# A change to a kernel

A Trainium2 kernel in Tile for eight cores. Each change is traced through the code before it is run; then its result is given, and at the end why.

## The inputs

From the reference program:

~~~python
D_MODEL = 1024
BATCH = 1
SEQ = 1024
DEPTH = 1
DEC_BATCH = 1
DEC_SEQ = 512
PAST_LEN = 128
D_FF = 2816
N_HEADS_A = 8
N_KV_A = 2
HEAD_DIM_A = 64
GROUP_A = N_HEADS_A // N_KV_A
WINDOW = 128
BLOCK = 128
N_HEADS_B = 8
Q_LORA = 256
KV_LORA = 128
NOPE_B = 64
ROPE_B = 32
QK_DIM_B = NOPE_B + ROPE_B
V_DIM_B = 64
ROPE_THETA = 10000.0
EPS = 1e-6
A_Q = N_HEADS_A * HEAD_DIM_A
A_KV = N_KV_A * HEAD_DIM_A
IN_WIDTH = A_Q + 2 * A_KV + Q_LORA + KV_LORA + ROPE_B
MIX_WIDTH = N_HEADS_A * HEAD_DIM_A + N_HEADS_B * V_DIM_B
N_MOD = 9
kernel_name = "hymba_swa_mla_macaron_adaln_encoder"
_drawn_inputs = setup_float32
def setup_float32(seed: int = 0) -> dict:
    key = jax.random.key(0)
    ks = jax.random.split(key, 32)
    f32 = jnp.float32
    def nrm(k, shape, std):
        return jax.random.normal(k, shape, f32) * std
    def gain(k, dim):
        return 1.0 + 0.02 * jax.random.normal(k, (DEPTH, dim), f32)
    L = DEPTH
    return {
        "x_prompt": nrm(ks[0], (BATCH, SEQ, D_MODEL), 1.0),
        "x_sample": nrm(ks[1], (DEC_BATCH, DEC_SEQ, D_MODEL), 1.0),
        "c_prompt": nrm(ks[2], (BATCH, D_MODEL), 1.0),
        "c_sample": nrm(ks[3], (DEC_BATCH, D_MODEL), 1.0),
        "ada_w": nrm(ks[4], (L, D_MODEL, N_MOD * D_MODEL), D_MODEL ** -0.5),
        "ada_b": nrm(ks[5], (L, N_MOD * D_MODEL), 0.02),
        "ffn1_norm": gain(ks[6], D_MODEL),
        "ffn1_wg": nrm(ks[7], (L, D_MODEL, D_FF), D_MODEL ** -0.5),
        "ffn1_wu": nrm(ks[8], (L, D_MODEL, D_FF), D_MODEL ** -0.5),
        "ffn1_wd": nrm(ks[9], (L, D_FF, D_MODEL), D_FF ** -0.5),
        "mix_norm": gain(ks[10], D_MODEL),
        "w_in": nrm(ks[11], (L, D_MODEL, IN_WIDTH), D_MODEL ** -0.5),
        "swa_q_norm": gain(ks[12], HEAD_DIM_A),
        "swa_k_norm": gain(ks[13], HEAD_DIM_A),
        "swa_sink": nrm(ks[14], (L, N_HEADS_A), 0.5),
        "mla_q_lora_norm": gain(ks[15], Q_LORA),
        "mla_w_uq": nrm(ks[16], (L, Q_LORA, N_HEADS_B * QK_DIM_B), Q_LORA ** -0.5),
        "mla_kv_lora_norm": gain(ks[17], KV_LORA),
        "mla_w_ukv": nrm(ks[18], (L, KV_LORA, N_HEADS_B * (NOPE_B + V_DIM_B)), KV_LORA ** -0.5),
        "mla_q_norm": gain(ks[19], QK_DIM_B),
        "mla_k_norm": gain(ks[20], QK_DIM_B),
        "w_out": nrm(ks[21], (L, MIX_WIDTH, D_MODEL), MIX_WIDTH ** -0.5),
        "ffn2_norm": gain(ks[22], D_MODEL),
        "ffn2_wg": nrm(ks[23], (L, D_MODEL, D_FF), D_MODEL ** -0.5),
        "ffn2_wu": nrm(ks[24], (L, D_MODEL, D_FF), D_MODEL ** -0.5),
        "ffn2_wd": nrm(ks[25], (L, D_FF, D_MODEL), D_FF ** -0.5),
        "final_norm": gain(ks[26], D_MODEL),
    }
def setup_float32(seed=0):
    import zlib
    import numpy as np
    out = dict(_drawn_inputs(seed))
    spreads = {}
    factors = {'ffn1_norm': 6.682,
     'mix_norm': 8.0,
     'swa_q_norm': 8.0,
     'swa_k_norm': 8.0,
     'swa_sink': 8.0,
     'mla_q_lora_norm': 8.0,
     'mla_kv_lora_norm': 8.0,
     'mla_q_norm': 8.0,
     'mla_k_norm': 8.0,
     'ffn2_norm': 7.522,
     'final_norm': 2.823}
    for name, (base, spread) in spreads.items():
        noise = np.random.default_rng([zlib.crc32(name.encode()), seed]).standard_normal(out[name].shape)
        drawn = base * np.exp(spread * noise) if base else spread * noise
        out[name] = __import__('jax').numpy.asarray(drawn.astype(out[name].dtype))
    for name, factor in factors.items():
        out[name] = (out[name] * factor).astype(out[name].dtype)
    return out
def setup_inputs():
    return {k: jnp.asarray(v).astype(jnp.bfloat16) for k, v in setup_float32(0).items()}
~~~

## The kernel

This version passes the check below. Parts that the changes do not touch are left out, as marked.

~~~python
from contextlib import ExitStack
import numpy as np
import ml_dtypes
from concourse import mybir
import concourse.bass as bass
from concourse.libnrt import PhysicalAddress
from concourse.replica_groups import logical_to_physical_core_id
from concourse.kernels.custom_comms.operand import get_peer_info
BF = mybir.dt.bfloat16
F32 = mybir.dt.float32
H = mybir.dt.float16
AF = mybir.ActivationFunctionType
OP = mybir.AluOpType
AX = mybir.AxisListType
SET_LE = "natural_log_exp_and_others"
SET_SI = "silu_and_others"
EPS = 1e-6
AMP = 16.0
def input_shard_spec():
    m = ("core_a", "core_b", "hbm")
    return {"x_prompt": (None, m, None), "x_sample": (None, m, None)}
def _const_tables():
    eye = np.eye(128)
    def rot(n, d):
        r = np.zeros((128, 128))
        for b in range(n):
            for i in range(d // 2):
                r[b * d + i + d // 2, b * d + i] = -1
                r[b * d + i, b * d + i + d // 2] = 1
        return r
# ... lines 31 to 42 left out
    trig = np.zeros((8, 128, 4, 192))
# ... lines 44 to 50 left out
        trig[p] = np.stack([np.cos(a1), np.sin(a1), np.cos(a2), np.sin(a2)], axis=1)
# ... lines 52 to 58 left out
def kernel(tc, ins, outs):
    nc = tc.nc
    ALL = [list(range(8))]
# ... lines 62 to 65 left out
    W = {k: ins[k][0] for k in ("ada_w", "ffn1_wg", "ffn1_wu", "ffn1_wd", "w_in", "mla_w_uq", "mla_w_ukv",
                                "w_out", "ffn2_wg", "ffn2_wu", "ffn2_wd")}
    with tc.sbuf_pool(name="one", bufs=1) as pool, \
            tc.sbuf_pool(name="wf", bufs=3) as wpool, \
            tc.sbuf_pool(name="act", bufs=2) as apool:
        PS = {}
        stk = {}
        def psum_phase(nb, nsm):
            if "s" in stk:
                stk.pop("s").close()
            if nb + nsm == 0:
                return
            es = ExitStack()
            PS["sm"] = es.enter_context(tc.psum_pool(name="psm", bufs=nsm, reuse_waits="tile"))
            if nb:
                PS["big"] = es.enter_context(tc.psum_pool(name="pb", bufs=nb, reuse_waits="tile"))
            stk["s"] = es
        psum_phase(2, 4)
        def big(dtype=F32):
            return PS["big"].tile([128, 1024], F32, name="big", tag="big")
        def small():
            return PS["sm"].tile([128, 512], F32, name="sm", tag="sm")
        def smallh(dtype):
            return PS["sm"].tile([128, 1024], dtype, name="smh", tag="sm")
        pid = nc.sync.partition_id()
        def tab(name):
            tc.stamp_issue_order_token(tc.keep_in_program_order(nc.scalar.preload_act_table_set(name)).ins, "acttab")
        strict = [True]
        def act(out, in_, func, **kw):
            i = nc.scalar.activation(out, in_, func, **kw)
            if strict[0] and func in (AF.Ln, AF.Exp, AF.Silu):
                tc.stamp_issue_order_token(i.ins, "acttab")
            return i
        def after(ins_, dep):
            tc.add_manual_dep(ins_.ins, dep.ins.name, mybir.DependencyInfo(
                mybir.DependencyClass.Sync, mybir.DependencyReason.DATA))
        crow = pool.tile([16, 128], BF, name="crow")
# ... lines 103 to 105 left out
        cst = pool.tile([128, 1760], H, name="cst")
        nc.scalar.dma_start(out=cst[:, 0:128], in_=cst_d[:, 0:128])
        ada1 = wpool.tile([128, 8, 256], BF, name="ada1", tag="wg")
        nc.sync.dma_start(out=ada1[:], in_=W["ada_w"][:, bass.ds(pid * 256, 256)].rearrange("(c p) f -> p c f", p=128))
        xA = pool.tile([128, 1536], BF, name="xA", tag="ks")[:, 0:1024]
        xB = pool.tile([128, 1040], BF, name="xB", tag="vs")[0:64, 0:1024]
        nc.scalar.dma_start(out=xA, in_=ins["x_prompt"][0])
        nc.scalar.dma_start(out=xB, in_=ins["x_sample"][0])
        prow0 = pool.tile([8, 128], BF, name="prow0")
        nc.scalar.dma_start(out=prow0[:], in_=ins["ffn1_norm"][0].rearrange("(k p) -> k p", p=128))
        adab = pool.tile([2, 1152], BF, name="adab")
        nc.sync.dma_start(out=adab[:, 0:256], in_=ins["ada_b"][0, bass.ds(pid * 256, 256)].partition_broadcast(2))
        prow = pool.tile([48, 128], BF, name="prow")
        sinkb = pool.tile([128, 8], BF, name="sinkb")
# ... lines 120 to 124 left out
        ONES = cst[:, 512:640]
        SEL = cst[:, 640:1024].rearrange("p (h m) -> p h m", h=4)
        BO32 = cst[:, 1408:1536]
        EH = cst[:, 1536:1760]
        PLC = cst[:, 1024:1408].rearrange("p (h m) -> p h m", h=4)
        identb = pool.tile([128, 128], BF, name="identb")
        nc.vector.tensor_copy(identb[:], ident)
        cb = pool.tile([128, 4], F32, name="cb")
# ... lines 133 to 136 left out
        sc = pool.tile([128, 16], H, name="sc")
# ... lines 138 to 143 left out
        m1 = pool.tile([2, 256], H, name="m1")
        m1_done = nc.vector.tensor_tensor(m1[:], pm1[0:2, 0:256], adab[:, 0:256], OP.add)
        G1t = pool.tile([128, 8, 8, 192], H, name="G1t", tag="T2")
# ... lines 147 to 151 left out
        par = pool.tile([128, 48], F32, name="par")
# ... lines 153 to 155 left out
        sinkB = pool.tile([128, 4], BF, name="sinkB")
        def late_params(gatei):
            def d(**kw):
                after(nc.gpsimd.dma_start(**kw), gatei)
# ... lines 160 to 174 left out
        def late_params2():
            pp = smallh(BF)
            after(nc.tensor.transpose(pp[:, 0:48], prow[:], identb[0:48, 0:48]), mm_last[0])
            nc.vector.tensor_copy(par[:, 8:48], pp[:, 8:48])
            nc.vector.memset(par[64:96, 37:38], 1.0)
            after(nc.vector.tensor_copy(sinkB[0:64, :], sinkb[0:64, 0:4]), mm_last[0])
            after(nc.vector.tensor_copy(sinkB[64:128, :], sinkb[64:128, 4:8]), mm_last[0])
        MpA = pool.tile([128, 8, 97], H, name="MpA")
        MpB = pool.tile([128, 4, 97], H, name="MpB")
        nc.gpsimd.memset(MpA[:], 0.0)
        nc.gpsimd.memset(MpB[:], 0.0)
        xres = pool.tile([128, 8, 192], F32, name="xres")
        hbuf = pool.tile([128, 8, 256], H, name="hbuf")
        xn_t = pool.tile([128, 4096], H, name="xn_t", tag="T5")
        xnA = xn_t[:, 0:1024]
        xnB = xn_t[0:64, 1024:2048]
        sq = pool.tile([128, 1536], BF, name="sqd", tag="sq3")
        st = pool.tile([128, 8], F32, name="st")
# ... lines 193 to 203 left out
        mods = pool.tile([128, 72, 2], F32, name="mods")
        Am = pool.tile([128, 3, 8, 2], F32, name="Am")
        id2 = cst[0:2, 0:2]
        def expand(G, k0, n):
            pmx = small()
            for k in range(n):
                nc.tensor.matmul(pmx[:, 2 * k:2 * k + 2], G[:, k * 128:k * 128 + 128], id2, start=True, stop=True)
            return nc.vector.tensor_copy(mods[:, k0:k0 + n, :], pmx[:, 0:2 * n].rearrange("p (k s) -> p k s", s=2))
        ag1_done = expand(G1.rearrange("p r f -> p (r f)"), 0, 16)
        def make_A(i):
            nc.vector.scalar_tensor_tensor(Am[:, i], mods[:, 24 * i + 8:24 * i + 16, :], 1.0,
                                           par[:, 8 * i:8 * i + 8].unsqueeze(2).to_broadcast([128, 8, 2]), OP.add, OP.mult)
# ... lines 216 to 230 left out
        gate = pool.tile([128, 3, 8, 2], F32, name="gate")
        mm_last = [None]
        CORD = (0, 2, 4, 6, 1, 3, 5, 7)
        q_done = [None]
        def ffn(wgn, wun, wdn, gi, pre, hook, evac):
# ... lines 236 to 240 left out
            for g in range(11):
                tg = wpool.tile([128, 8, 256], BF, name="wg", tag="wg")
                tu = wpool.tile([128, 8, 256], BF, name="wu", tag="wu")
                td = wpool.tile([128, 2, 1024], BF, name="wd", tag="wd")
# ... lines 245 to 254 left out
                for j in range(2):
# ... lines 256 to 260 left out
                    s = apool.tile([128, 192], F32, name="s", tag="s")
                    act(s[:], pg[:, 0:192], AF.Silu)
                    a = apool.tile([128, 192], H, name="a", tag="a", bufs=4)
# ... lines 264 to 273 left out
            if gi == 2:
                for s_, (lo, hi) in enumerate(((0, 128), (128, 192))):
                    for i, (td, j, a) in enumerate(late):
                        for c in CORD:
                            nc.tensor.matmul(acc[c][:, lo:hi], td[:, j, c * 128:c * 128 + 128], a[:, lo:hi], start=False, stop=(i == 3), skip_group_check=True)
                    evac(s_, lo, hi, acc)
                return
            for i, (td, j, a) in enumerate(late[0:3]):
                for c in range(8):
                    nc.tensor.matmul(acc[c], td[:, j, c * 128:c * 128 + 128], a[:], start=False, stop=False, skip_group_check=True)
            td, j, a = late[3]
            for c in CORD:
                nc.tensor.matmul(acc[c], td[:, j, c * 128:c * 128 + 128], a[:], start=False, stop=True, skip_group_check=True)
            for n, c in enumerate(CORD):
                evac(c, acc[c], gi, n)
        def residual(c, src, gi, n):
            nc.vector.scalar_tensor_tensor(xres[:, c, 0:128], src[:, 0:128], gate[:, gi, c, 0:1], xres[:, c, 0:128], OP.mult, OP.add)
            if n % 2:
                nc.vector.scalar_tensor_tensor(xres[:, c, 128:192], src[:, 128:192], gate[:, gi, c, 1:2], xres[:, c, 128:192], OP.mult, OP.add)
            else:
                t = apool.tile([128, 64], F32, name="rt", tag="rt", bufs=3)
                act(t[:], src[:, 128:192], AF.Copy, scale=gate[:, gi, c, 1:2])
                nc.gpsimd.tensor_tensor(xres[:, c, 128:192], xres[:, c, 128:192], t[:], OP.add)
        def square(out, c, n):
            if n in (1, 3, 5):
                nc.gpsimd.tensor_tensor(out, xres[:, c], xres[:, c], OP.mult)
            else:
                act(out, xres[:, c], AF.Square)
        sqt = {}
        def resid_sq(c, src, gi, n):
            residual(c, src, gi, n)
            if n == 0:
                sqt["sq"] = pool.tile([128, 1536], BF, name="sqx", tag="sq3")[:].rearrange("p (c f) -> p c f", c=8)
                sqt["p"] = small()
            square(sqt["sq"][:, c], c, n)
            nc.tensor.matmul(sqt["p"][:, 0:192], ONES, sqt["sq"][:, c], start=(n == 0), stop=(n == 7))
        def rstd_of():
            p = sqt["p"]
            r = pool.tile([128, 192], F32, name="rstd", tag="rstd")
            act(r[:], p[:, 0:192], AF.Ln, scale=1.0 / 1024, bias=cb[:, 0:1])
            act(r[:], r[:], AF.Exp, scale=-0.5)
            return r
        def modnorm(i):
            r = rstd_of()
            for c in range(8):
                t = apool.tile([128, 192], H, name="mt", tag="mt", bufs=4)
                eng = nc.gpsimd if c in (3, 6) else nc.vector
                eng.tensor_tensor(t[:], xres[:, c], r[:], OP.mult)
                for s, (lo, hi) in enumerate(((0, 128), (128, 192))):
                    if c % 2:
                        nc.vector.tensor_scalar(hbuf[:, c, lo:hi], t[:, lo:hi], Am[:, i, c, s:s + 1], mods[:, 24 * i + c, s:s + 1], OP.mult, OP.add)
                    else:
                        act(hbuf[:, c, lo:hi], t[:, lo:hi], AF.Identity, scale=Am[:, i, c, s:s + 1], bias=mods[:, 24 * i + c, s:s + 1])
        wmix = {}
        trig = pool.tile([128, 4, 192], H, name="trig")
        mask = pool.tile([128, 704], BF, name="mask")
        wq = pool.tile([128, 8, 512], BF, name="wq", tag="wqt")
        wqr = pool.tile([128, 2, 256], BF, name="wqr")
        ada2t = pool.tile([128, 8192], BF, name="ada2t", tag="T1")
        ada2 = ada2t[:, 0:3072].rearrange("p (c f) -> p c f", c=8)
        G2t = pool.tile([128, 8, 2, 520], H, name="G2t", tag="T3")
        G2 = G2t[0:2].rearrange("p a b c -> p (a b c)")[:, 0:3072].rearrange("p (r f) -> p r f", r=8)
        def pre1(g):
            if g == 1:
                after(nc.sync.dma_start(out=ada2, in_=W["ada_w"][:, bass.ds(pid * 384 + 2048, 384)].rearrange("(c p) f -> p c f", p=128)), m1_done)
                late_params(m1_done)
            if g == 10:
                wi = W["w_in"].rearrange("(c p) f -> p c f", p=128)
                after(nc.sync.dma_start(out=wmix["in"], in_=wi[:, :, 512:1184]), mm_last[0])
                after(nc.sync.dma_start(out=wmix["ukv"], in_=W["mla_w_ukv"]), mm_last[0])
                after(nc.sync.dma_start(out=trig[:], in_=trig_d[bass.ds(pid, 1)].rearrange("o p (k f) -> (o p) k f", k=4)), mm_last[0])
                after(nc.sync.dma_start(out=wmix["stg"][:], in_=wi[:, :, 0:512]), mm_last[0])
                after(nc.sync.dma_start(out=wmix["uq"], in_=W["mla_w_uq"].rearrange("(c p) f -> p c f", p=128)), mm_last[0])
                after(nc.sync.dma_start(out=mask[:], in_=mask_d[bass.ds(pid, 1)].rearrange("o p f -> (o p) f")), mm_last[0])
        def hook1(g):
            if g == 3:
# ... lines 350 to 352 left out
                m2 = pool.tile([2, 512], H, name="m2")
# ... lines 354 to 358 left out
            if g == 8:
                late_params2()
                expand(G2.rearrange("p r f -> p (r f)"), 16, 24)
                make_A(1)
                nc.vector.tensor_scalar(gate[:, 0], mods[:, 16:24, :], 0.5 * AMP, None, OP.mult)
                wm = pool.tile([128, 8192], BF, name="wm", tag="T1")
                wmix["in"] = wm[:, 0:5376].rearrange("p (c f) -> p c f", c=8)
                wmix["uq"] = wm[:, 5376:6912].rearrange("p (c f) -> p c f", c=2)
                wmix["ukv"] = wm[:, 6912:7936]
                wmix["stg"] = pool.tile([128, 8, 512], BF, name="wqs", tag="T5")
        ffn("ffn1_wg", "ffn1_wu", "ffn1_wd", 0, pre1, hook1, resid_sq)
        ada2b = []
        for i in range(2):
            t_ = wpool.tile([128, 8, 256], BF, name="ada2b", tag=("wg", "wu")[i])
# ... lines 373 to 375 left out
        w_in, wuq, wukv = wmix["in"], wmix["uq"], wmix["ukv"]
        strict[0] = False
        modnorm(1)
        nc.vector.tensor_copy(hbuf[:, :, 192:256], hbuf[:, :, 128:192])
        psum_phase(0, 8)
        for c in range(8):
            nc.gpsimd.tensor_copy(wq[:, c].rearrange("p (h g d) -> p h g d", g=2, h=4),
                                  wmix["stg"][:, c].rearrange("p (g h d) -> p h g d", g=2, h=4))
        uq4 = wuq.rearrange("p c (h d) -> p c h d", h=8)
        for c in range(2):
            nc.gpsimd.tensor_copy(wqr[:, c].rearrange("p (h d) -> p h d", h=8), uq4[:, c, :, 64:96])
            nc.gpsimd.memset(uq4[:, c, :, 64:96], 0.0)
        smallsend = pool.tile([128, 448], H, name="ssend")
        sg = pool.tile([128, 12, 448], H, name="sg")
        for lo in (0, 10):
            nc.gpsimd.memset(sg[:, lo:lo + 2, :], 0.0)
        Ksend = pool.tile([128, 8, 192], H, name="Ksend", tag="ks")[0:96]
        Vsend = pool.tile([128, 2, 520], H, name="Vsend", tag="vs")
        nc.gpsimd.memset(Vsend[:], 1.0)
        Kg = pool.tile([128, 8, 8, 192], H, name="Kg", tag="T2")[0:97]
        nc.gpsimd.memset(Kg[96:97], 1.0)
        Vg = pool.tile([128, 8, 2, 520], H, name="Vg", tag="T3")
        Qm = pool.tile([97, 8, 192], H, name="Qm")
        def zmm(out, sel):
            for c in range(8):
                nc.tensor.matmul(out, sel(c), hbuf[:, c, 0:192], start=(c == 0), stop=(c == 7))
        def rs(p_in, n, nt, nfe, folded, tag):
            t = apool.tile([128, 2, 192], F32, name="rsl", tag="rsl")[0:n, 0:nt]
            o = apool.tile([128, 2, 192], H, name="rso", tag=tag)[0:n, 0:nt]
            if folded:
                act(t, p_in, AF.Ln, bias=cb[0:n, 1:2] if nfe == 64 else cb[0:n, 2:3])
            else:
                act(t, p_in, AF.Ln, scale=1.0 / nfe, bias=cb[0:n, 0:1])
            act(o, t, AF.Exp, scale=-0.5)
            return o
        def pair(p):
            return p[:, 0:384].rearrange("p (t f) -> p t f", t=2)
        zc = small()
# ... lines 414 to 423 left out
        ckq = apool.tile([128, 192], BF, name="ckq")
        act(ckq[:], zc[:, 0:192], AF.Square)
        pck = small()
        nc.tensor.matmul(pck[:, 0:192], ONES, ckq[:], start=True, stop=True)
        rck = rs(pck[:, 0:192].unsqueeze(1), 128, 1, 128, False, "rs1")
        ckn = pool.tile([128, 256], H, name="ckn")
        nc.vector.scalar_tensor_tensor(ckn[:, 0:192], zc[:, 0:192], par[:, 34:35], rck[:, 0], OP.mult, OP.mult)
        nc.vector.tensor_copy(ckn[:, 192:256], ckn[:, 128:192])
        def rope_front(pzv, nt, gcol):
            zg = apool.tile([128, 2, 192], H, name="zg", tag="zg", bufs=3)[:, 0:nt]
            zz = apool.tile([128, 2, 192], BF, name="zq", tag="zq", bufs=3)[:, 0:nt]
            act(zz, pzv, AF.Square)
            nc.vector.tensor_scalar(zg, pzv, par[:, gcol:gcol + 1], None, OP.mult)
            return zg, zz
        def rope_back(zg, p_rot, nt, r, C, S, outap):
            t1 = apool.tile([128, 2, 192], H, name="t1", tag="t1")[:, 0:nt]
            nc.vector.tensor_tensor(t1, p_rot, S.to_broadcast([128, nt, 192]), OP.mult)
            nc.vector.tensor_tensor(zg, zg, C.to_broadcast([128, nt, 192]), OP.mult)
            if r is None:
                nc.vector.tensor_tensor(outap, zg, t1, OP.add)
            else:
                nc.vector.tensor_tensor(zg, zg, t1, OP.add)
                nc.vector.tensor_tensor(outap, zg, r, OP.mult)
        zg, zz = rope_front(zc[:, 192:384].unsqueeze(1), 1, 36)
        pkk = small()
        nc.tensor.matmul(pkk[:, 0:192], BO64, zz[:, 0], start=True, stop=True)
        nc.tensor.matmul(pkk[:, 192:384], R64, zg[:, 0], start=True, stop=True)
        rk_ = rs(pkk[:, 0:192].unsqueeze(1), 128, 1, 64, False, "rs1")
        nc.vector.tensor_copy(smallsend[:, 0:256], ze[:, 192:448])
        rope_back(zg, pkk[:, 192:384].unsqueeze(1), 1, rk_, trig[:, 0:1], trig[:, 1:2], smallsend[:, 256:448].unsqueeze(1))
        with tc.collective(replica_groups=ALL, shared_outs=[sg[:, 2:10, :]], sems=1) as cc:
            (r0,) = cc.sems
            cc.remote_dma_broadcast_einops(sg[:, 2:10, :], smallsend[:], remote_sem=r0, repeat="R p f -> S p R f")
            cc.wait_inc(r0, 16, acquire=[sg[:, 2:10, :]])
        krg = pool.tile([96, 192], H, name="krg")
        krq = pool.tile([96, 192], BF, name="krq")
        nc.gpsimd.memset(krg[:], 0.0)
        nc.gpsimd.memset(krq[:], 0.0)
        nc.vector.tensor_scalar(krg[64:96, :], ze[64:96, 0:192], par[64:96, 38:39], None, OP.mult)
        act(krq[64:96, :], ze[64:96, 0:192], AF.Square)
        pkr = small()
        nc.tensor.matmul(pkr[0:96, 0:192], R32[0:96, 0:96], krg[:], start=True, stop=True)
        krt = pool.tile([96, 192], H, name="krt")
        nc.vector.tensor_tensor(krt[64:96, :], pkr[64:96, 0:192], trig[64:96, 3, :], OP.mult)
        nc.vector.tensor_tensor(krg[64:96, :], krg[64:96, :], trig[64:96, 2, :], OP.mult)
        nc.vector.tensor_tensor(krg[64:96, :], krg[64:96, :], krt[64:96, :], OP.add)
        for j in range(2):
            zmm(zd[:, 192 * j:192 * j + 192], lambda c: w_in[:, c, 256 + 128 * j:384 + 128 * j])
        cqq = apool.tile([128, 2, 192], BF, name="cqq")
        act(cqq[:], pair(zd), AF.Square)
        pcq = small()
        for j in range(2):
            nc.tensor.matmul(pcq[:, 0:192], ONES, cqq[:, j], start=(j == 0), stop=(j == 1))
        rcq = rs(pcq[:, 0:192].unsqueeze(1), 128, 1, 256, False, "rs1")
        cqn = pool.tile([128, 2, 192], H, name="cqn")
        for j in range(2):
            nc.vector.scalar_tensor_tensor(cqn[:, j], zd[:, 192 * j:192 * j + 192], par[:, 32 + j:33 + j], rcq[:, 0], OP.mult, OP.mult)
        wv = wukv.rearrange("p (h d) -> p h d", h=8)
        Vs = Vsend[:].rearrange("p s (h d) -> p s h d", h=8)
        for s in range(2):
            pv = small()
            nc.tensor.matmul(pv[:, 0:512], ckn[:, 128 * s:128 * s + 128], wv[:, :, 64:128], start=True, stop=True)
            if s == 0:
                nc.vector.tensor_copy(Vs[:, s, :, 0:64], pv[:, 0:512].rearrange("p (h d) -> p h d", h=8))
            else:
                act(Vs[:, s, :, 0:64], pv[:, 0:512].rearrange("p (h d) -> p h d", h=8), AF.Copy)
        knq = pool.tile([128, 1536], BF, name="knq", tag="otk")[0:64].rearrange("p (c f) -> p c f", c=8)
        def heads_pre(pre, sqt_, dst, nrow, gcol):
            for hp in range(4):
                pv_ = pair(small())
                pre(hp, pv_)
                act(sqt_[:, 2 * hp:2 * hp + 2, :], pv_[0:64], AF.Square)
                o_ = dst[0:nrow, 2 * hp:2 * hp + 2, :]
                if hp % 2:
                    act(o_, pv_[0:nrow], AF.Copy, scale=par[0:nrow, gcol:gcol + 1])
                else:
                    nc.vector.tensor_scalar(o_, pv_[0:nrow], par[0:nrow, gcol:gcol + 1], None, OP.mult)
        def heads_scale(first_l, first_r, sqt_, dst, folded, tag):
            ss = small()
            nc.tensor.matmul(ss[:, 0:384], first_l, first_r, start=True, stop=False, skip_group_check=True)
            for h in range(8):
                o = 96 - 32 * (h % 4)
                nc.tensor.matmul(ss[:, 192 * (h // 4):192 * (h // 4) + 192], EH[0:64, o:o + 128], sqt_[:, h, :], start=False, stop=(h % 4 == 3), skip_group_check=True)
            r = rs(pair(ss), 128, 2, 96, folded, tag)
            for hp in range(4):
                bc = pair(small())
                for hh in range(2):
                    h = 2 * hp + hh
                    nc.tensor.matmul(bc[0:96, hh], SEL[:, h % 4, :], r[:, h // 4], start=True, stop=True)
                o_ = dst[0:96, 2 * hp:2 * hp + 2, :]
                q_done[0] = nc.vector.tensor_tensor(o_, o_, bc[0:96], OP.mult)
        def k_pre(hp, pv_):
            for h in range(2):
                nc.tensor.matmul(pv_[0:64, h, :], wv[:, 2 * hp + h, 0:64], ckn[:, 0:192], start=True, stop=True)
        nc.gpsimd.tensor_copy(Ksend[64:96], krg[64:96, :].unsqueeze(1).to_broadcast([32, 8, 192]))
        heads_pre(k_pre, knq, Ksend, 64, 38)
        heads_scale(ONES[0:96, :], krq[:].unsqueeze(1).to_broadcast([96, 2, 192]), knq, Ksend, False, "rs2")
        with tc.collective(replica_groups=ALL, shared_outs=[Kg[0:96], Vg[:]], sems=2) as cc:
            r1, r2 = cc.sems
            cc.remote_dma_broadcast_einops(Vg[:].rearrange("p r s f -> p r (s f)"), Vsend[:].rearrange("p s f -> p (s f)"), remote_sem=r2, repeat="R p f -> S p R f")
            cc.remote_dma_broadcast_einops(Kg[0:96].rearrange("p r h f -> p r (h f)"), Ksend.rearrange("p h f -> p (h f)"), remote_sem=r1, repeat="R p f -> S p R f")
            cc.wait_inc(r1, 16, acquire=[Kg[0:96]])
            cc.wait_inc(r2, 16, acquire=[Vg[:]])
        for i in range(2):
# ... lines 528 to 530 left out
        for c in range(8):
            nc.tensor.matmul(pm[0:2, 0:512], scv[:, c, :], ada2b[c // 4][:].rearrange("p a b -> p (a b)")[:, (c % 4) * 512:(c % 4) * 512 + 512], start=(c == 0), stop=(c == 7))
        m3 = pool.tile([2, 512], H, name="m3")
        nc.vector.tensor_tensor(m3[:], pm[0:2, 0:512], adab[:, 640:1152], OP.add)
        G3 = pool.tile([128, 4096], H, name="G3", tag="T5")[0:2].rearrange("p (r f) -> p r f", r=8)
        with tc.collective(replica_groups=ALL, shared_outs=[G3], sems=1) as cc:
            (r3,) = cc.sems
            cc.remote_dma_broadcast_einops(G3, m3[:], remote_sem=r3, repeat="R p f -> S p R f")
            cc.wait_inc(r3, 16, acquire=[G3])
        qs = pool.tile([128, 4, 192], H, name="qs")
        for i in range(2):
            zg, zz = rope_front(pair(zq[i]), 2, 35)
            p1 = small()
            nc.tensor.matmul(p1[:, 0:384], BO64, zz, start=True, stop=True)
            p2 = small()
            nc.tensor.matmul(p2[:, 0:384], R64, zg, start=True, stop=True)
            r = rs(pair(p1), 128, 2, 64, True, "rs2")
            rope_back(zg, pair(p2), 2, r, trig[:, 0:1], trig[:, 1:2], qs[:, 2 * i:2 * i + 2, :])
        uqv = wuq.rearrange("p c (h d) -> p c h d", h=8)
        prq = small()
        for i in range(2):
            for c in range(2):
                nc.tensor.matmul(prq[:, 192 * i:192 * i + 192], wqr[:, c, 128 * i:128 * i + 128], cqn[:, c], start=(c == 0), stop=(c == 1))
        qrg, qrq = rope_front(pair(prq), 2, 39)
        prr = small()
        nc.tensor.matmul(prr[:, 0:384], R32, qrg, start=True, stop=True)
        qrr = pool.tile([128, 2, 192], H, name="qrr")
        rope_back(qrg, pair(prr), 2, None, trig[:, 2:3], trig[:, 3:4], qrr[:])
        qnq = pool.tile([128, 1536], BF, name="qnq", tag="sq3")[0:64].rearrange("p (c f) -> p c f", c=8)
        def q_pre(hp, pv_):
            for hh in range(2):
                h = 2 * hp + hh
                nc.tensor.matmul(pv_[0:96, hh], PLC[:, h % 4, :], qrr[:, h // 4], start=True, stop=False)
                for c in range(2):
                    nc.tensor.matmul(pv_[0:96, hh], uqv[:, c, h, :], cqn[:, c], start=False, stop=(c == 1))
        heads_pre(q_pre, qnq, Qm, 96, 37)
        heads_scale(BO32, qrq, qnq, Qm, True, "rs2")
        w_out = pool.tile([128, 8192], BF, name="w_out", tag="T1")[:].rearrange("p (c f) -> p c f", c=8)
        nc.sync.dma_start(out=w_out, in_=W["w_out"].rearrange("(c p) f -> p c f", p=128))
        psum_phase(2, 4)
        oT = pool.tile([128, 1536], H, name="oT", tag="otk")[:].rearrange("p (c f) -> p c f", c=8)
        pv_reg = nc.vector.partition_id()
        kwA = pool.tile([128, 3, 128], H, name="kwA")
        vwA = pool.tile([128, 3, 128], H, name="vwA")
        kwB = pool.tile([128, 5, 64], H, name="kwB")
        vwB = pool.tile([128, 3, 128], H, name="vwB")
# ... lines 577 to 579 left out
        for i in range(3):
            nc.vector.tensor_copy(vwB[0:64, i:i + 1, :], sg[0:64, bass.ds(pv_reg + 2 * i, 1), 128:256])
            if i < 2:
                nc.vector.tensor_copy(vwB[64:128, i:i + 1, :], sg[64:128, bass.ds(pv_reg + 2 * i + 1, 1), 128:256])
        kwAf = kwA[:].rearrange("p a b -> p (a b)")
        kwBf = kwB[:].rearrange("p a b -> p (a b)")
        sk2 = sinkb[:].rearrange("p (j t) -> p t j", j=2)
        nk = (128, 128, 64)
        MS = {mybir.EngineType.PE, mybir.EngineType.Activation, mybir.EngineType.DVE}
        sw = [dict() for _ in range(4)]
        def s_score(t):
            S = big()
            Sv = S[:].rearrange("p (b f) -> p b f", b=2)
            S2 = PS["sm"].tile([128, 512], F32, name="sb", tag="sb", bufs=2)
            for j in range(2):
                nc.tensor.matmul(Sv[:, j, 0:384], identb[:], mask[:, 0:384], start=True, stop=False, skip_group_check=True)
                nc.tensor.matmul(Sv[:, j, 384:385], identb[:], sk2[:, t, j:j + 1], start=False, stop=True, skip_group_check=True)
            nc.tensor.matmul(S2[:, 0:320], identb[:], mask[:, 384:704], start=True, stop=False, skip_group_check=True)
            nc.tensor.matmul(S2[:, 320:321], identb[:], sinkB[:, t:t + 1], start=False, stop=True, skip_group_check=True)
            for j in range(2):
                nc.tensor.matmul(Sv[:, j, 0:384], qs[64 * j:64 * j + 64, t, 0:128], kwAf[64 * j:64 * j + 64], start=False, stop=True, skip_group_check=True)
            for j in range(2):
                nc.tensor.matmul(S2[64 * j:64 * j + 64, 0:320], qs[64 * j:64 * j + 64, t, 128:192], kwBf[64 * j:64 * j + 64], start=False, stop=True, skip_group_check=True)
            sw[t].update(S=Sv, S2=S2)
        def s_max(t):
            mx = apool.tile([128, 4], F32, name="mx", tag="mx", bufs=3)
            nc.vector.tensor_reduce(mx[:, 0:2], sw[t]["S"][:, :, 0:385], AX.X, OP.max, negate=True)
            nc.vector.tensor_reduce(mx[:, 2:3], sw[t]["S2"][:, 0:321], AX.X, OP.max, negate=True)
            sw[t]["mx"] = mx
        def s_exp(t):
            mx = sw[t]["mx"]
            sm = apool.tile([128, 4], F32, name="smx", tag="smx", bufs=3)
            P = apool.tile([128, 3, 386], H, name="P", tag="P")
            for i in range(2):
                act(P[:, i, 0:385], sw[t]["S"][:, i, 0:385], AF.Exp, bias=mx[:, i:i + 1], accum_out=sm[:, i:i + 1])
            act(P[:, 2, 0:321], sw[t]["S2"][:, 0:321], AF.Exp, bias=mx[:, 2:3], accum_out=sm[:, 2:3])
            sw[t].update(P=P, sm=sm)
        def s_diag(t):
            sm = sw[t]["sm"]
            nc.vector.reciprocal(sm[:, 0:3], sm[:, 0:3])
            dg = apool.tile([128, 3, 128], H, name="dg", tag="dg")
            for i in range(3):
                nc.vector.tensor_scalar(dg[:, i], ident, sm[:, i:i + 1], None, OP.mult)
            sw[t]["dg"] = dg
        def s_tr(t):
            P, dg = sw[t]["P"], sw[t]["dg"]
            PT = apool.tile([128, 3, 384], H, name="PT", tag="PT")
            for i in range(3):
                pt = PS["sm"].tile([128, 512], F32, name="pt", tag="pt", bufs=2)
                n = nk if i == 2 else (128, 128, 128)
                for k in range(3):
                    nc.tensor.matmul(pt[0:n[k], 128 * k:128 * k + 128], P[:, i, 128 * k:128 * k + n[k]], dg[:, i], start=True, stop=True)
                if i < 2:
                    act(PT[:, i], pt[:, 0:384], AF.Copy)
                else:
                    act(PT[:, 2, 0:256], pt[:, 0:256], AF.Copy)
                    act(PT[0:64, 2, 256:384], pt[0:64, 256:384], AF.Copy)
            sw[t]["PT"] = PT
        def s_pv(t):
            lo = 64 * (t % 2)
            PT = sw[t]["PT"]
            po = PS["sm"].tile([128, 512], F32, name="po", tag="pt", bufs=2)
# ... lines 642 to 668 left out
        make_A(2)
        nc.vector.tensor_scalar(gate[:, 1], mods[:, 40:48, :], 1.0, None, OP.mult)
        nc.vector.tensor_scalar(gate[:, 2], mods[:, 64:72, :], 0.5 * AMP, None, OP.mult)
        VgB = pool.tile([128, 8, 512], BF, name="VgB", tag="wqt")[:].rearrange("p a b -> p (a b)")[:, 0:2080].bitcast(H).rearrange("p (i f) -> p i f", i=4)
        vgp = Vg[:].rearrange("p (i e) s f -> p e i s f", e=2)
        nc.gpsimd.tensor_copy(VgB[0:64], vgp[0:64, 0, :, 1, :])
        nc.gpsimd.tensor_copy(VgB[64:128], vgp[64:128, 1, :, 1, :])
        oA = pool.tile([128, 8, 64], H, name="oA")
        oB = pool.tile([64, 8, 64], H, name="oB")
        rA = pool.tile([128, 16], F32, name="rA")
        Vga = Vg[:].rearrange("p r s (h d) -> p r s h d", h=8)
        VgBv = VgB.rearrange("p i (h d) -> p i h d", h=8)
        ml = {}
        def m_max(h):
            S = big()
            if h < 8:
                for b in range(2):
                    nc.tensor.matmul(S[:, 512 * b:512 * b + 512], Qm[0:96, h, 0:128], Kg[0:96, 4 * b:4 * b + 4, h, 0:128], start=True, stop=True)
                nc.vector.tensor_reduce(MpA[:, h, 96:97], S[:], AX.X, OP.max, negate=True)
            else:
                u = h - 8
                for i in (0, 1):
                    for j in range(2):
                        hh = 4 * u + 2 * i + j
                        nc.tensor.matmul(S[64 * j:64 * j + 64, 512 * i:512 * i + 512], Qm[0:96, hh, 128:192], Kg[0:96, :, hh, 128:192], start=True, stop=True)
                nc.vector.tensor_reduce(MpB[:, 2 * u:2 * u + 2, 96], S[:].rearrange("p (i f) -> p i f", i=2), AX.X, OP.max, negate=True)
        def m_row(p):
            pma = small()
            n = 2 if p < 4 else 4
            for i in range(n):
                nc.tensor.matmul(pma[0:97, 128 * i:128 * i + 128], MpA[:, 2 * p + i, :] if p < 4 else MpB[:, i, :], ident, start=True, stop=True)
            if p < 4:
                act(Qm[96:97, 2 * p:2 * p + 2, 0:128], pma[96:97, 0:256].rearrange("p (h f) -> p h f", h=2), AF.Copy)
            else:
                act(Qm[96:97, :, 128:192], pma[96:97, 0:512].rearrange("p (h f) -> p h f", h=8), AF.Copy)
        def m_exp(h):
            S = big()
            if h < 8:
                for s in range(8):
                    nc.tensor.matmul(S[:, 128 * s:128 * s + 128], Kg[0:97, s, h, 0:128], Qm[0:97, h, 0:128], start=True, stop=True)
            else:
                Sv = S[:].rearrange("p (h i q) -> p h i q", h=4, i=4)
                for h4 in range(4):
                    hh = 4 * (h - 8) + h4
                    for i in range(4):
                        for e in range(2):
                            nc.tensor.matmul(Sv[64 * e:64 * e + 64, h4, i, :], Kg[0:97, 2 * i + e, hh, 128:192], Qm[0:97, hh, 128:192], start=True, stop=True)
            PM = apool.tile([128, 1024], H, name="PM", tag="PM")
            act(PM[:], S[:], AF.Exp)
            ml[h] = PM
        def m_pv(h):
            PM = ml[h]
            if h < 8:
                if h % 2 == 0:
                    ml["po"] = small()
                po = ml["po"]
# ... lines 725 to 727 left out
                if i == 1:
# ... lines 729 to 731 left out
                    nc.vector.reciprocal(rr, pov[:, :, 64:65])
                    nc.vector.tensor_tensor(oA[:, 2 * u:2 * u + 2, :], pov[:, :, 0:64], rr.to_broadcast([128, 2, 64]), OP.mult)
            else:
                hq = h - 8
                PMv = PM[:].rearrange("p (h i q) -> p h i q", h=4, i=4)
                po = small()
                for h4 in range(4):
                    for i in range(4):
                        nc.tensor.matmul(po[0:64, 65 * h4:65 * h4 + 65], PMv[:, h4, i, :], VgBv[:, i, 4 * hq + h4, :], start=(i == 0), stop=(i == 3))
                pov = po[0:64, 0:260].rearrange("p (h d) -> p h d", h=4)
                rr = rA[0:64, 8 + 4 * hq:12 + 4 * hq].unsqueeze(2)
                nc.vector.reciprocal(rr, pov[:, :, 64:65])
                nc.vector.tensor_tensor(oB[:, 4 * hq:4 * hq + 4, :], pov[:, :, 0:64], rr.to_broadcast([64, 4, 64]), OP.mult)
        def m_tr(u):
            pt = smallh(H)
            if u < 4:
                nc.tensor.transpose(pt[:, 0:128], oA[:, 2 * u:2 * u + 2, :].rearrange("p h d -> p (h d)"), ident)
                nc.vector.tensor_copy(oT[:, 4 + u, 0:128], pt[:, 0:128])
            else:
                for i in range(4):
                    nc.tensor.transpose(pt[:, 64 * i:64 * i + 64], oB[:, 2 * i:2 * i + 2, :].rearrange("p h d -> p (h d)"), ident[0:64, 0:64])
                nc.vector.tensor_copy(oT[:, 4:8, 128:192], pt[:, 0:256].rearrange("p (i f) -> p i f", i=4))
        U = (8, 9, 0, 1, 2, 3, 4, 5, 6, 7)
# ... lines 755 to 769 left out
        for k in range(7):
            for d in CORD:
                nc.tensor.matmul(yv[d], w_out[:, k, 128 * d:128 * d + 128], oT[:, k, :], start=(k == 0 and d % 2 == 0), stop=False, skip_group_check=True)
        m_tr(3)
        for d in CORD:
            nc.tensor.matmul(yv[d], w_out[:, 7, 128 * d:128 * d + 128], oT[:, 7, :], start=False, stop=True, skip_group_check=True)
        for n, d in enumerate(CORD):
            resid_sq(d, yv[d], 1, n)
        modnorm(2)
        fin = {}
        def final_tokens(s_, lo, hi, acc):
            n = hi - lo
            if s_ == 0:
                fin["x"] = pool.tile([128, 1536], H, name="xfin", tag="sq3")[:].rearrange("p (c f) -> p c f", c=8)
                fin["st"] = pool.tile([128, 12], F32, name="stf")
                fin["sq"] = pool.tile([128, 1536], H, name="sqf", tag="otk")
            px = smallh(H)
            st_ = fin["st"][0:n, 6 * s_:6 * s_ + 6]
            z = pool.tile([128, 1024], H, name="zf", tag="zf")
            zv = z[:].rearrange("p (k e f) -> p e k f", e=2, f=128)
            gv = gB.rearrange("p (k e f) -> p e k f", e=2, f=128)
            for i, c in enumerate(CORD):
                xo = fin["x"][:, c, lo:hi]
                if s_ == 0 and i in (4, 5):
                    t = apool.tile([128, 192], F32, name="s", tag="s")
                    act(t[:, lo:hi], acc[c][:, lo:hi], AF.Copy, scale=gate[:, 2, c, s_:s_ + 1])
                    nc.gpsimd.tensor_tensor(xo, xres[:, c, lo:hi], t[:, lo:hi], OP.add)
                else:
                    v = nc.vector.scalar_tensor_tensor(xo, acc[c][:, lo:hi], gate[:, 2, c, s_:s_ + 1], xres[:, c, lo:hi], OP.mult, OP.add)
                    if s_ == 1:
                        after(v, fin["done"])
                nc.tensor.transpose(px[0:n, 128 * i:128 * i + 128], xo, ident)
                if i % 4 == 3:
                    e = i // 4
                    pe = px[0:n, 512 * e:512 * e + 512].rearrange("p (k f) -> p k f", k=4)
                    act(fin["sq"][0:n, 512 * e:512 * e + 512].rearrange("p (k f) -> p k f", k=4), pe, AF.Square, accum_out=st_[:, e:e + 1])
                    nc.vector.tensor_tensor(zv[0:n, e], pe, gv[0:n, e], OP.mult)
                    if e == 0:
                        nc.vector.tensor_scalar(st_[:, 2:3], st_[:, 0:1], 1.0 / 1024, EPS, OP.mult, OP.add)
            act(st_[:, 3:4], st_[:, 1:2], AF.Ln, scale=1.0 / 1024, bias=st_[:, 2:3])
            act(st_[:, 4:5], st_[:, 3:4], AF.Exp, scale=-0.5)
            fin["done"] = nc.vector.tensor_scalar((yA, yB)[s_], z[0:n], st_[:, 4:5], None, OP.mult)
        psum_phase(2, 4)
        strict[0] = True
        YA = pool.tile([128, 8, 8, 192], BF, name="YA", tag="T2")[:].rearrange("p a b c -> p (a b c)")[:, 0:8192].rearrange("p (r f) -> p r f", r=8)
        YB = pool.tile([128, 8, 2, 520], BF, name="YB", tag="T3")[0:64].rearrange("p a b c -> p (a b c)")[:, 0:8192].rearrange("p (r f) -> p r f", r=8)
        yA = pool.tile([128, 1536], BF, name="yA", tag="ks")[:, 0:1024]
        yB = pool.tile([128, 1040], BF, name="yB", tag="vs")[0:64, 0:1024]
        gB = pool.tile([128, 4096], BF, name="gB", tag="T5")[:, 0:1024]
        def hook2(g):
            if g == 1:
                nc.sync.dma_start(out=gB, in_=ins["final_norm"][0].partition_broadcast(128))
            if g == 2:
                nc.gpsimd.memset(YA[:, 1:8], 0.0)
                nc.gpsimd.memset(YB[:, 1:8], 0.0)
        ffn("ffn2_wg", "ffn2_wu", "ffn2_wd", 2, lambda g: None, hook2, final_tokens)
        nc.sync.dma_start(out=outs[0][0, 0:128, :], in_=yA)
        nc.scalar.dma_start(out=outs[1][0, 0:64, :], in_=yB)
        with tc.collective(replica_groups=ALL, shared_outs=[YA, YB], sems=2) as cc:
            for arm in tc.SwitchCoreId([mybir.EngineType.Pool], n=128):
# ... lines 830 to 833 left out
                if r:
                    for i, (Y, y) in enumerate(((YA, yA), (YB, yB))):
                        cc.remote_dma(Y[:, r, :], y, remote_sem=cc.sems[i], pid=peer[r].peer_pid,
                                      routing_id=peer[r].peer_routing_id, dma_engine_mask=peer[r].peer_dma_mask)
                else:
                    cc.wait_entry_barrier(synchronizes=[YA, YB])
                    n = sum(bin(peer[i].peer_dma_mask).count("1") for i in range(1, 8))
# ... lines 841 to 846 left out
~~~

## The check

Each version is built for the chip and then run in the instruction-level simulator with its race detector on. The run must end, and the outputs must be finite and agree with the reference within bounds. A version can fail by a data race, a semaphore race, a deadlock, NaN or inf, wrong values, a read of memory that it has not written, or a refusal by the build. The simulator fills memory that was never written with NaN and refuses most reads of bytes that still belong to an earlier tile. Tile gives a tile its slot at its first write; tiles of one tag take their slots in the order in which the code first writes them, while other ready work may be reordered; a deadlock over slots is found when the kernel is built.

## Change 1, to the kernel above

~~~diff
--- before.py
+++ after.py
@@ -392,10 +392,11 @@
         Ksend = pool.tile([128, 8, 192], H, name="Ksend", tag="ks")[0:96]
         Vsend = pool.tile([128, 2, 520], H, name="Vsend", tag="vs")
         nc.gpsimd.memset(Vsend[:], 1.0)
-        Kg = pool.tile([128, 8, 8, 192], H, name="Kg", tag="T2")[0:97]
-        nc.gpsimd.memset(Kg[96:97], 1.0)
+        Kg = pool.tile([128, 8, 8, 192], H, name="Kg", tag="T2")
+        nc.gpsimd.memset(Kg[96:128], 1.0)
         Vg = pool.tile([128, 8, 2, 520], H, name="Vg", tag="T3")
-        Qm = pool.tile([97, 8, 192], H, name="Qm")
+        Qm = pool.tile([128, 8, 192], H, name="Qm")
+        nc.gpsimd.memset(Qm[96:128], 0.0)
         def zmm(out, sel):
             for c in range(8):
                 nc.tensor.matmul(out, sel(c), hbuf[:, c, 0:192], start=(c == 0), stop=(c == 7))
@@ -443,7 +444,12 @@
                 nc.vector.tensor_tensor(outap, zg, t1, OP.add)
             else:
                 nc.vector.tensor_tensor(zg, zg, t1, OP.add)
-                nc.vector.tensor_tensor(outap, zg, r, OP.mult)
+                if isinstance(outap, list):
+                    nc.vector.tensor_tensor(outap[0], zg[0:64], r[0:64], OP.mult)
+                    nc.vector.tensor_tensor(outap[1], zg[64:128, :, 0:128], r[64:128, :, 0:128], OP.mult)
+                    nc.vector.tensor_tensor(outap[2], zg[64:128, :, 128:192], r[64:128, :, 128:192], OP.mult)
+                else:
+                    nc.vector.tensor_tensor(outap, zg, r, OP.mult)
         zg, zz = rope_front(zc[:, 192:384].unsqueeze(1), 1, 36)
         pkk = small()
         nc.tensor.matmul(pkk[:, 0:192], BO64, zz[:, 0], start=True, stop=True)
@@ -537,7 +543,8 @@
             (r3,) = cc.sems
             cc.remote_dma_broadcast_einops(G3, m3[:], remote_sem=r3, repeat="R p f -> S p R f")
             cc.wait_inc(r3, 16, acquire=[G3])
-        qs = pool.tile([128, 4, 192], H, name="qs")
+        qs = pool.tile([128, 4, 384], H, name="qs")
+        nc.gpsimd.memset(qs[:], 0.0)
         for i in range(2):
             zg, zz = rope_front(pair(zq[i]), 2, 35)
             p1 = small()
@@ -545,7 +552,7 @@
             p2 = small()
             nc.tensor.matmul(p2[:, 0:384], R64, zg, start=True, stop=True)
             r = rs(pair(p1), 128, 2, 64, True, "rs2")
-            rope_back(zg, pair(p2), 2, r, trig[:, 0:1], trig[:, 1:2], qs[:, 2 * i:2 * i + 2, :])
+            rope_back(zg, pair(p2), 2, r, trig[:, 0:1], trig[:, 1:2], [qs[0:64, 2 * i:2 * i + 2, 0:192], qs[64:128, 2 * i:2 * i + 2, 256:384], qs[64:128, 2 * i:2 * i + 2, 192:256]])
         uqv = wuq.rearrange("p c (h d) -> p c h d", h=8)
         prq = small()
         for i in range(2):
@@ -597,9 +604,8 @@
             nc.tensor.matmul(S2[:, 0:320], identb[:], mask[:, 384:704], start=True, stop=False, skip_group_check=True)
             nc.tensor.matmul(S2[:, 320:321], identb[:], sinkB[:, t:t + 1], start=False, stop=True, skip_group_check=True)
             for j in range(2):
-                nc.tensor.matmul(Sv[:, j, 0:384], qs[64 * j:64 * j + 64, t, 0:128], kwAf[64 * j:64 * j + 64], start=False, stop=True, skip_group_check=True)
-            for j in range(2):
-                nc.tensor.matmul(S2[64 * j:64 * j + 64, 0:320], qs[64 * j:64 * j + 64, t, 128:192], kwBf[64 * j:64 * j + 64], start=False, stop=True, skip_group_check=True)
+                nc.tensor.matmul(Sv[:, j, 0:384], qs[:, t, 256 * j:256 * j + 128], kwAf, start=False, stop=True, skip_group_check=True)
+            nc.tensor.matmul(S2[:, 0:320], qs[:, t, 128:256], kwBf, start=False, stop=True, skip_group_check=True)
             sw[t].update(S=Sv, S2=S2)
         def s_max(t):
             mx = apool.tile([128, 4], F32, name="mx", tag="mx", bufs=3)
@@ -683,14 +689,14 @@
             S = big()
             if h < 8:
                 for b in range(2):
-                    nc.tensor.matmul(S[:, 512 * b:512 * b + 512], Qm[0:96, h, 0:128], Kg[0:96, 4 * b:4 * b + 4, h, 0:128], start=True, stop=True)
+                    nc.tensor.matmul(S[:, 512 * b:512 * b + 512], Qm[:, h, 0:128], Kg[:, 4 * b:4 * b + 4, h, 0:128], start=True, stop=True)
                 nc.vector.tensor_reduce(MpA[:, h, 96:97], S[:], AX.X, OP.max, negate=True)
             else:
                 u = h - 8
                 for i in (0, 1):
                     for j in range(2):
                         hh = 4 * u + 2 * i + j
-                        nc.tensor.matmul(S[64 * j:64 * j + 64, 512 * i:512 * i + 512], Qm[0:96, hh, 128:192], Kg[0:96, :, hh, 128:192], start=True, stop=True)
+                        nc.tensor.matmul(S[64 * j:64 * j + 64, 512 * i:512 * i + 512], Qm[:, hh, 128:192], Kg[:, :, hh, 128:192], start=True, stop=True)
                 nc.vector.tensor_reduce(MpB[:, 2 * u:2 * u + 2, 96], S[:].rearrange("p (i f) -> p i f", i=2), AX.X, OP.max, negate=True)
         def m_row(p):
             pma = small()
@@ -705,14 +711,14 @@
             S = big()
             if h < 8:
                 for s in range(8):
-                    nc.tensor.matmul(S[:, 128 * s:128 * s + 128], Kg[0:97, s, h, 0:128], Qm[0:97, h, 0:128], start=True, stop=True)
+                    nc.tensor.matmul(S[:, 128 * s:128 * s + 128], Kg[:, s, h, 0:128], Qm[:, h, 0:128], start=True, stop=True)
             else:
                 Sv = S[:].rearrange("p (h i q) -> p h i q", h=4, i=4)
                 for h4 in range(4):
                     hh = 4 * (h - 8) + h4
                     for i in range(4):
                         for e in range(2):
-                            nc.tensor.matmul(Sv[64 * e:64 * e + 64, h4, i, :], Kg[0:97, 2 * i + e, hh, 128:192], Qm[0:97, hh, 128:192], start=True, stop=True)
+                            nc.tensor.matmul(Sv[64 * e:64 * e + 64, h4, i, :], Kg[:, 2 * i + e, hh, 128:192], Qm[:, hh, 128:192], start=True, stop=True)
             PM = apool.tile([128, 1024], H, name="PM", tag="PM")
             act(PM[:], S[:], AF.Exp)
             ml[h] = PM
@@ -785,8 +791,8 @@
                 fin["sq"] = pool.tile([128, 1536], H, name="sqf", tag="otk")
             px = smallh(H)
             st_ = fin["st"][0:n, 6 * s_:6 * s_ + 6]
-            z = pool.tile([128, 1024], H, name="zf", tag="zf")
-            zv = z[:].rearrange("p (k e f) -> p e k f", e=2, f=128)
+            z = pool.tile([128, 8192], H, name="zf", tag="T1")[:, 0:1024]
+            zv = z.rearrange("p (k e f) -> p e k f", e=2, f=128)
             gv = gB.rearrange("p (k e f) -> p e k f", e=2, f=128)
             for i, c in enumerate(CORD):
                 xo = fin["x"][:, c, lo:hi]
~~~

### Trace

1. The hunks, in order.
   - `Kg` (tag `T2`) loses its `[0:97]` slice; the Pool memset to 1.0 grows from row 96 to rows 96:128.
   - `Qm` grows from 97 to 128 partitions and gets a Pool memset of rows 96:128 to 0.
   - `rope_back` accepts a list of three outputs.
   - `qs` grows from `[128, 4, 192]` to `[128, 4, 384]` with a Pool memset to 0.
   - The query call passes three `qs` slices.
   - `s_score` contracts over 128 rows; one matmul replaces the two into `S2`.
   - `m_max` and `m_exp` contract over 128 rows of `Qm` and `Kg`.
   - `z` moves from its own tag `zf` to `T1`, as columns 0:1024 of an 8192-column tile.

2. `Kg` contents. Are all 128 rows written before they are read? The broadcast fills `Kg[0:96]` from `Ksend`, whose rows 0:64 come from `heads_pre` and rows 64:96 from the copy of `krg`. `wait_inc(r1, 16, acquire=[Kg[0:96]])` orders that against readers. Rows 96:128 come from `nc.gpsimd.memset(Kg[96:128], 1.0)`. The two ranges meet at 96 without overlap, so no peer's write lands on the constant rows. `shared_outs=[Kg[0:96], Vg[:]]` and its rearrange work on the unsliced tile as well. Every row has a writer.

3. `Qm` at `m_max`. The old code read rows 0:96 and left the max row out. Does row 96 now add something? For h=0 the row is 0 from the memset, against 1.0 in `Kg`: the product is 0, and rows 97:127 also give 0. Row 96 of heads 2p and 2p+1 is written by `m_row(p)`, from `MpA[:, 2 * p + i, :]`, whose column 96 is what `m_max(2p)` and `m_max(2p+1)` write. So `m_row(p)` must follow both to carry either maximum. For p=0 these are heads 0 and 1; for p=3, heads 6 and 7. `m_row(4)` writes columns 128:192 of all heads from all four `MpB` entries, which `m_max(8)` and `m_max(9)` supply. The schedule lines are left out, but any order useful to the old code also suits this one. The new ACT write after PE read on row 96 is a same-tile overlap, and the framework places that wait.

4. `Qm` at `m_exp`. Row 96 holds the negated maximum times 1.0; rows 97:127 hold 0 times 1.0. The sum equals the old 97-row product. `heads_pre` and `heads_scale` write only rows 0:96 of `Qm`, so the zero rows survive. For h=8 the slice `Qm[:, hh, 128:192]` gets its row 96 from `m_row(4)`. The values agree.

5. Operand legality in the MLA part. `Kg[:, 4 * b:4 * b + 4, h, 0:128]` is 4 × 128 = 512 columns, and `Kg[:, :, hh, 128:192]` is 8 × 64 = 512, both one bank of fp32 output. The outputs at partitions 0 and 64 are unchanged. Contractions of 128 use all 128 rows of the array. The memsets start at partition 96 over 32 partitions in SBUF, which Pool may write.

6. `rope_back` with the list, i=0. `zg` and `r` are both `[128, 2, 192]`. First output: `qs[0:64, 0:2, 0:192]` against `[64, 2, 192]`. Second: `qs[64:128, 0:2, 256:384]` against columns 0:128. Third: `qs[64:128, 0:2, 192:256]` against columns 128:192. Widths 192, 128 and 64 match. Could VectorE hang on inputs from different quadrants? In each instruction both inputs start at the same partition, 0 or 64, so the Trainium skill's condition (two SBUF tensor inputs starting in different quadrants) is not met. The other two callers pass an ordinary output and keep their old branches. For i=1 the slices move to t=2:4.

7. The `qs` zero-fill. Can the Pool memset land after the VectorE writes and erase them? It is traced before them on the same tile, so the write-after-write edge gives a semaphore. Could it be stuck behind the `r3` wait if that wait holds Pool? That would delay the query rope, but `G3` needs only each core's `m3`, made from `ada2b` and `adab`, never `qs`. No circle forms between the cores.

8. `s_score` by hand. For j=0 the stationary is columns 0:128: rows 0:64 hold head group 0, rows 64:128 hold zeros. For j=1 it is columns 256:384: rows 0:64 were written only to column 191, so they are zero, and rows 64:128 hold the prompt queries of group 1. For `S2`, columns 128:256: output partitions 0:64 come from columns 128:192, nonzero only in rows 0:64; partitions 64:128 come from columns 192:256, nonzero only in rows 64:128. This is the old block layout at t=0, 2 and 3 alike.

9. Zero times what? The other half of `kwAf` and `kwBf` must be finite. The old pair of matmuls already read both 64-row halves over all 384 and 320 columns, so those bytes are written; they come from `sg`, zeros at the padding or finite fp16 keys. No NaN enters through the zeros.

10. PSUM flags in `S2`. The mask matmul with `start=True` clears the bank's bits and sets columns 0:320 on 128 partitions; the sink overwrites column 320 where the bit is clear; the merged matmul with `start=False` adds to 0:320 on all partitions. The Trainium skill gives exactly this rule for a set bit. For `Sv`, j=0 and j=1 occupy separate banks. Fewer row tiles are in play than before, so that hazard shrinks.

11. `z` in `T1`. Size: 8192 × 2 = 16384 bytes, the same as `w_out`, so the slot does not grow. The printed first writes in the tag are `ada2t`, `wm`, `w_out`, `z` (s_=0), `z` (s_=1). Is `w_out` still needed? Its last reader is the k=7 matmul loop before `modnorm(2)`, ahead of the second ffn. The second `z` waits for the first one's reader, `fin["done"]`, as the single `zf` slot made it do; the s_=1 VectorE residuals wait on that too. Nothing before that reader needs the second `z`. Read bytes: `zv[0:n, e]` for e=0, 1 fills 2 × 512 columns, all of `z[0:n]`; the remaining 7168 columns are never read. `z.rearrange` on a sliced view is the form other tiles use.

12. Space. `qs` adds 1536 bytes a partition, dropping `zf` frees 2048, and `Qm` keeps its 3072. The change saves 512 bytes.

13. Parts of `ffn`, `hook1`, `late_params`, `m_pv`, `s_pv` and `_const_tables` are left out; nothing printed points to a fault there.

14. Forecast. No fault was found. The riskiest new access is `m_max` reading row 96 of `Qm`, closed by `nc.gpsimd.memset(Qm[96:128], 0.0)` and by `m_row` needing the maxima first. The version is expected to pass.

Verdict before the run: it passes the check (chance of passing: 90 in 100).

### Result

The version passed the check.

## Why change 1 passed

A near version was refused by the build:

~~~text
AssertionError: matmul: the stationary operand (lhsT) lowers to [[1536, 128], [192, 2], [1, 64]], which must be a [K, M] pattern with exactly one free dimension (got 3 dims including the partition dim); slice or rearrange lhsT so its free dims merge (the compiler back end: "RHS AP can only have one free dimension")
~~~

From that version to this one (the hunks that bear on the fault; one other is left out):

~~~diff
--- before.py
+++ after.py
@@ -446,6 +446,7 @@
                 nc.vector.tensor_tensor(zg, zg, t1, OP.add)
                 if isinstance(outap, list):
-                    for j in range(2):
-                        nc.vector.tensor_tensor(outap[j], zg[64 * j:64 * j + 64], r[64 * j:64 * j + 64], OP.mult)
+                    nc.vector.tensor_tensor(outap[0], zg[0:64], r[0:64], OP.mult)
+                    nc.vector.tensor_tensor(outap[1], zg[64:128, :, 0:128], r[64:128, :, 0:128], OP.mult)
+                    nc.vector.tensor_tensor(outap[2], zg[64:128, :, 128:192], r[64:128, :, 128:192], OP.mult)
                 else:
                     nc.vector.tensor_tensor(outap, zg, r, OP.mult)
@@ -543,5 +544,5 @@
             cc.remote_dma_broadcast_einops(G3, m3[:], remote_sem=r3, repeat="R p f -> S p R f")
             cc.wait_inc(r3, 16, acquire=[G3])
-        qs = pool.tile([128, 4, 2, 192], H, name="qs")
+        qs = pool.tile([128, 4, 384], H, name="qs")
         nc.gpsimd.memset(qs[:], 0.0)
         for i in range(2):
@@ -552,5 +553,5 @@
             nc.tensor.matmul(p2[:, 0:384], R64, zg, start=True, stop=True)
             r = rs(pair(p1), 128, 2, 64, True, "rs2")
-            rope_back(zg, pair(p2), 2, r, trig[:, 0:1], trig[:, 1:2], [qs[64 * j:64 * j + 64, 2 * i:2 * i + 2, j] for j in range(2)])
+            rope_back(zg, pair(p2), 2, r, trig[:, 0:1], trig[:, 1:2], [qs[0:64, 2 * i:2 * i + 2, 0:192], qs[64:128, 2 * i:2 * i + 2, 256:384], qs[64:128, 2 * i:2 * i + 2, 192:256]])
         uqv = wuq.rearrange("p c (h d) -> p c h d", h=8)
         prq = small()
@@ -604,6 +605,6 @@
             nc.tensor.matmul(S2[:, 320:321], identb[:], sinkB[:, t:t + 1], start=False, stop=True, skip_group_check=True)
             for j in range(2):
-                nc.tensor.matmul(Sv[:, j, 0:384], qs[:, t, j, 0:128], kwAf, start=False, stop=True, skip_group_check=True)
-            nc.tensor.matmul(S2[:, 0:320], qs[:, t, :, 128:192], kwBf, start=False, stop=True, skip_group_check=True)
+                nc.tensor.matmul(Sv[:, j, 0:384], qs[:, t, 256 * j:256 * j + 128], kwAf, start=False, stop=True, skip_group_check=True)
+            nc.tensor.matmul(S2[:, 0:320], qs[:, t, 128:256], kwBf, start=False, stop=True, skip_group_check=True)
             sw[t].update(S=Sv, S2=S2)
         def s_max(t):
~~~

The easiest place to break is the merged `S2` matmul. Its stationary operand must place sample queries of group 0 in rows 0:64, those of group 1 in rows 64:128, zeros elsewhere, and still have one free dimension. The message states that rule: lhsT must be "a [K, M] pattern with exactly one free dimension".

The near version kept `qs` as `[128, 4, 2, 192]` and read `qs[:, t, :, 128:192]`. That lowers to `[[1536, 128], [192, 2], [1, 64]]`: two runs of 64 that start 192 elements apart and cannot merge, so the build refused it.

Here `qs` is `[128, 4, 384]`. Group 1's sample queries go to columns 192:256, directly after group 0's at 128:192, so `qs[:, t, 128:256]` is one run of 128. Group 1's prompt queries move to 256:384, and `256 * j` selects 0:128 or 256:384.

The values hold because `nc.gpsimd.memset(qs[:], 0.0)` leaves zeros in the unwritten half of each block. In `Kg` and `Qm`, rows 97:128 contribute 0 times 1.0, and row 96 of `Qm` is 0 until `m_row` writes it.

`z` in `T1` has the 16384 bytes of `w_out`, whose last printed reader precedes the second `ffn`.

On a chip. No chip run of this version is shown, and a pass in the simulator leaves that open.

The trace in hindsight. The forecast was right. Step 8 decided it: it places both groups inside columns 128:256 and finds the old block layout. Its words on values hold, but it did not name the single free dimension of lhsT, the rule that the near version broke; step 5 checked column counts and partitions only. Step 12 is sound: `qs` grows from 1536 to 3072 bytes, and dropping `zf` frees 2048, so 512 are saved. Step 3 leaned on the left-out schedule for the order of `m_max` and `m_row`, and step 13 on other left-out parts; the pass settles both for the simulator.

To carry over. When two matmuls are merged by zero-padding the stationary operand, check that the slice read as lhsT still lowers to one free dimension, and that every padded row and column is written with zero before it is read.
